# A change to a kernel

A Trainium2 kernel in Tile. Each change is traced through the code before it is run; then its result is given, and at the end why.

## The inputs

From the reference program:

~~~python
D_MODEL = 1024
BATCH = 1
SEQ = 512
DEPTH = 1
DEC_BATCH = 1
DEC_SEQ = 32
PAST_LEN = 512
CHUNK = 64
D_MIX = D_MODEL
RET_WIDTH = D_MIX // 2
RET_HEADS = 4
RET_DK = RET_WIDTH // RET_HEADS
RET_DV = RET_WIDTH // RET_HEADS
RET_ROPE_BASE = 10000.0
ATT_WIDTH = D_MIX - RET_WIDTH
ATT_HEADS = 8
ATT_DH = ATT_WIDTH // ATT_HEADS
ATT_ROT = ATT_DH // 4
IDX_HEADS = 8
IDX_DH = 64
IDX_ROT = IDX_DH // 4
TOPK_MAX = 256
ROPE_THETA = 500000.0
Q_BLOCK = 128
D_FF = 2816
LN_EPS = 1e-5
ALPHA = (2.0 * DEPTH) ** 0.25
BETA = (8.0 * DEPTH) ** -0.25
NEG = -1e30
IN_SIZES = (RET_WIDTH, RET_WIDTH, RET_HEADS * RET_DV, RET_HEADS * RET_DV,
            ATT_WIDTH, ATT_WIDTH, ATT_WIDTH, IDX_HEADS * IDX_DH, IDX_DH, IDX_HEADS)
IN_BETA = (1.0, 1.0, BETA, 1.0, 1.0, 1.0, BETA, 1.0, 1.0, 1.0)
D_IN = sum(IN_SIZES)
kernel_name = "hybrid_retention_dsa_streaming_encoder_step"
F32 = jnp.float32
_drawn_inputs = setup_inputs
def setup_inputs(seed: int = 0) -> dict:
    key = jax.random.key(seed)
    ks = jax.random.split(key, 32)
    nrm = jax.random.normal
    d_in_scale = jnp.asarray(np.concatenate([np.full((s,), b, np.float32) for s, b in zip(IN_SIZES, IN_BETA)]))
    return {
        'x_prompt': nrm(ks[0], (BATCH, SEQ, D_MODEL), F32),
        'x_sample': nrm(ks[1], (DEC_BATCH, DEC_SEQ, D_MODEL), F32),
        'c_prompt': nrm(ks[2], (BATCH, D_MODEL), F32),
        'c_sample': nrm(ks[3], (DEC_BATCH, D_MODEL), F32),
        'cache_k': nrm(ks[4], (DEPTH, DEC_BATCH, PAST_LEN, ATT_HEADS, ATT_DH), F32),
        'cache_v': nrm(ks[5], (DEPTH, DEC_BATCH, PAST_LEN, ATT_HEADS, ATT_DH), F32),
        'cache_idx_k': nrm(ks[6], (DEPTH, DEC_BATCH, PAST_LEN, IDX_DH), F32),
        'state_ret': nrm(ks[7], (DEPTH, DEC_BATCH, RET_HEADS, RET_DK, RET_DV), F32),
        'w_cond': nrm(ks[8], (DEPTH, D_MODEL, 9 * D_MODEL), F32) * (0.1 * D_MODEL ** -0.5),
        'b_cond': nrm(ks[9], (DEPTH, 9 * D_MODEL), F32) * 0.01,
        'ffn1_w_gate': nrm(ks[10], (DEPTH, D_MODEL, D_FF), F32) * D_MODEL ** -0.5,
        'ffn1_w_up': nrm(ks[11], (DEPTH, D_MODEL, D_FF), F32) * D_MODEL ** -0.5,
        'ffn1_w_down': nrm(ks[12], (DEPTH, D_FF, D_MODEL), F32) * (BETA * D_FF ** -0.5),
        'ln1_g': 1.0 + 0.02 * nrm(ks[13], (DEPTH, D_MODEL), F32),
        'ln1_b': 0.02 * nrm(ks[14], (DEPTH, D_MODEL), F32),
        'w_in': nrm(ks[15], (DEPTH, D_MODEL, D_IN), F32) * (D_MODEL ** -0.5) * d_in_scale,
        'w_out': nrm(ks[16], (DEPTH, D_MIX, D_MODEL), F32) * (BETA * D_MIX ** -0.5),
        'ln2_g': 1.0 + 0.02 * nrm(ks[17], (DEPTH, D_MODEL), F32),
        'ln2_b': 0.02 * nrm(ks[18], (DEPTH, D_MODEL), F32),
        'ffn2_w_gate': nrm(ks[19], (DEPTH, D_MODEL, D_FF), F32) * D_MODEL ** -0.5,
        'ffn2_w_up': nrm(ks[20], (DEPTH, D_MODEL, D_FF), F32) * D_MODEL ** -0.5,
        'ffn2_w_down': nrm(ks[21], (DEPTH, D_FF, D_MODEL), F32) * (BETA * D_FF ** -0.5),
        'ln3_g': 1.0 + 0.02 * nrm(ks[22], (DEPTH, D_MODEL), F32),
        'ln3_b': 0.02 * nrm(ks[23], (DEPTH, D_MODEL), F32),
    }
def setup_inputs(seed=0):
    import zlib
    import numpy as np
    out = dict(_drawn_inputs(seed))
    spreads = {}
    factors = {'ln2_g': 2.846, 'ln2_b': 2.875, 'ln3_g': 2.819, 'ln3_b': 2.91}
    for name, (base, spread) in spreads.items():
        noise = np.random.default_rng([zlib.crc32(name.encode()), seed]).standard_normal(out[name].shape)
        drawn = base * np.exp(spread * noise) if base else spread * noise
        out[name] = __import__('jax').numpy.asarray(drawn.astype(out[name].dtype))
    for name, factor in factors.items():
        out[name] = (out[name] * factor).astype(out[name].dtype)
    return out
~~~

## The kernel

This version passes the check below. Parts that the changes do not touch are left out, as marked.

~~~python
import math
from contextlib import ExitStack
import numpy as np
import concourse.bass as bass
import concourse.tile as tile
from concourse import mybir
from concourse._compat import with_exitstack
F32 = mybir.dt.float32
FR = mybir.dt.float32r
I32 = mybir.dt.int32
AF = mybir.ActivationFunctionType
ALU = mybir.AluOpType
NOSYNC = mybir.DependencyInfo(mybir.DependencyClass.NoSync, mybir.DependencyReason.DATA)
P = 128
D = 1024
ND = D // P
TP = 512
TS = 32
T = TP + TS
HT = T // 2
FF = 2816
NF = FF // P
ALPHA = 2.0 ** 0.25
EPS = 1e-5
NEG = -1e30
MARK = -3.4e38
GAM = [1.0 - 2.0 ** (-5.0 - h) for h in range(4)]
HALVES = ((0, HT), (HT, T))
SEGS = ((((0, HT), 0),), (((HT, TP), 0), ((TP, T), 1)))
DOWN_G = ((0, 8), (8, 15), (15, 22))
AHEAD = 3
SEVEN = (4, 14)
@with_exitstack
def encoder_layer_kernel(ctx, tc, xT, cT, wc1, w_e, w_cond, b_condT, lnp, w_gu1, w_dn1, w_in, w_out, w_gu2, w_dn2,
                         ckT, cv, cikT, s0, cmat, ropes, dec, csm,
                         yT, akT, avT, ikT, st_p, st_s):
    nc = tc.nc
    ctx.enter_context(nc.allow_low_precision("operands are split exactly into two float32r parts"))
    const = ctx.enter_context(tc.tile_pool(name="const", bufs=1))
    up = ctx.enter_context(tc.tile_pool(name="up", bufs=35))
    wr = ctx.enter_context(tc.tile_pool(name="wr", bufs=3))
    wh = ctx.enter_context(tc.tile_pool(name="wh", bufs=5))
    sp = ctx.enter_context(tc.tile_pool(name="sp", bufs=4))
    sm = ctx.enter_context(tc.tile_pool(name="sm", bufs=4))
    pp = ctx.enter_context(tc.tile_pool(name="pp", bufs=4, space=bass.MemoryType.PSUM))
    def unit(name, dt=F32):
        return up.tile([P, 2, T], dt, name=name, tag="u")
    def scr(name, shape=None, dt=F32):
        return sp.tile(shape or [P, T], dt, name=name, tag="s", bufs=4)
    def half_scr(name, shape=None):
        return sp.tile(shape or [P, HT], F32, name=name, tag="t", bufs=4)
    def bank(tag, name):
        return pp.tile([P, 512], F32, name=name, tag=tag, bufs=dict(a=3, l=2, t=2, o=1)[tag])
    last = {}
    def ordered(kind, r):
        if kind in last:
            tc.add_manual_dep(r.ins, last[kind], NOSYNC, reason="order of issue")
        last[kind] = r.ins.name
    def load(*a):
        ordered("load", nc.sync.dma_start(*a))
    def mm(*a, **kw):
        ordered("pe", nc.tensor.matmul(*a, **kw))
    def turned(*a):
        ordered("pe", nc.tensor.transpose(*a))
# ... lines 65 to 67 left out
    def resume(job, base):
        n = next(job, None)
        if n is not None:
            jobs.append((base + n, job))
    def spawn(job):
        resume(job, now[0] + 1)
    def tick():
        now[0] += 1
        due = [j for t, j in jobs if t <= now[0]]
        jobs[:] = [x for x in jobs if x[0] > now[0]]
        for job in due:
            resume(job, now[0])
    c_sb = const.tile([P, ND, 2], F32, name="c_sb")
    load(c_sb, cT)
    cm = const.tile([P, 3 * P], F32, name="cm")
    ident, ones, sel = cm[:, 0:P], cm[:, P:2 * P], cm[:, 2 * P:]
    bc = const.tile([P, 72], F32, name="bc")
    modT = const.tile([P, 2, 72], F32, name="modT")
    lp = const.tile([P, 6, ND], F32, name="lp")
    cz = const.tile([P, ND, 32], F32, name="cz")
    nc.vector.memset(cz, 0.0)
    ct = const.tile([P, ND, 2], F32, name="ct")
# ... lines 90 to 92 left out
    def mod(r, m):
        return modT[:, r, 8 * m:8 * m + 8]
    def fetch_w(src, n, name):
        raw = wr.tile([P, ND, P], F32, name=f"wr_{name}", tag="wr")
        load(raw[:, :n, :], src)
        return raw
    def split_w(raw, n, name, lo_eng=None, pool=None, pin=False, src=None):
        if pool is None:
            hl = wh.tile([P, 2, ND, P], FR, name=f"wh_{name}", tag="wh")
            hi, lo = hl[:, 0], hl[:, 1]
        else:
            hi, lo = (pool.tile([P, ND, P], FR, name=f"wu_{name}", tag="u") for _ in range(2))
        c = nc.scalar.copy(hi[:, :n, :], raw[:, :n, :])
        if "relu" in last:
            tc.add_manual_dep(c.ins, last.pop("relu"), NOSYNC, reason="order of issue")
# ... lines 108 to 115 left out
        return hi, lo
    def mm3(ps, hl, k, act, a, b, start, stop):
        hi, lo = hl
        mm(ps, hi[:, k, :], act[:, 0, a:b], start=start, stop=False)
        mm(ps, hi[:, k, :], act[:, 1, a:b], start=False, stop=False)
        mm(ps, lo[:, k, :], act[:, 0, a:b], start=False, stop=stop)
    stream = []
    split = []
    fetched = []
    def fetch_ahead():
        src, cnt, kw = stream[len(fetched)]
        fetched.append(fetch_w(src, cnt, "w"))
    def ensure(n):
        while len(split) < n and stream and stream[0]:
            if not fetched:
                fetch_ahead()
            src, cnt, kw = stream.pop(0)
            split.append(split_w(fetched.pop(0), cnt, "w", src=src, **kw))
    def next_w(ahead=AHEAD):
        ensure(1 + ahead)
        return split.pop(0)
    def queue_w(src, n=ND, **kw):
        stream.append((src, n, kw))
    def new_h(name):
        return [unit(f"{name}{d}", FR) for d in range(ND)]
    def k_outer(accs, act, i, step=2):
        a, b = HALVES[i]
        for k in range(ND):
            for hl, ps in accs:
                mm3(ps, hl, k, act[k], a, b, k == 0, k == ND - 1)
            if k % step == step - 1:
                tick()
    def ffn_mm(st, h, which, i, tag=None):
        hls, banks = st
        if hls[which] is None:
            hls[which] = next_w()
        a, b = HALVES[i]
        ps = bank(tag or ("a" if which == 0 else "lt"[i]), f"gu{which}_{i}")[:, :HT]
        for k in range(ND):
            mm3(ps, hls[which], k, h[k], a, b, k == 0, k == ND - 1)
        banks[which, i] = ps
        tick()
    def ffn_act(st, hid, i):
        a, b = HALVES[i]
        pg, pu = st[1][0, i], st[1][1, i]
        t = half_scr("tnh")
        nc.scalar.activation(t, pg, AF.Tanh, scale=0.5)
        nc.vector.scalar_tensor_tensor(t, t, 1.0, pg, op0=ALU.add, op1=ALU.mult)
        nc.vector.tensor_tensor(t, t, pu, op=ALU.mult)
        nc.scalar.copy(hid[:, 0, a:b], t)
        nc.vector.tensor_tensor(hid[:, 1, a:b], t, hid[:, 0, a:b].bitcast(F32), op=ALU.subtract)
    def ffn_up(h, hid):
        st = [None, None], {}
        for which in range(2):
            for i in range(2):
                ffn_mm(st, h, which, i)
        for i in range(2):
            ffn_act(st, hid, i)
    def xv(xr, d):
        return xr[d // 2][:, d % 2, :]
    def proj_residual(act, xr, coef, order, finish, need=(), ahead={}, final=None):
        last = order[-1][2] - 1
        hls, banks, left = {}, {}, {}
        Q = scr("Q", [P, 2, HT])
        S = scr("S", [P, 2, HT])
        def shift(i):
            a, b = HALVES[i]
            Si, Qi = S[:, i], Q[:, i]
            nc.vector.tensor_add(Si, xv(xr, 0)[:, a:b], xv(xr, 1)[:, a:b])
            nc.vector.tensor_add(Si, Si, xv(xr, 2)[:, a:b])
            nc.vector.tensor_add(Si, Si, xv(xr, 3)[:, a:b])
            pr = sp.tile([P, HT], FR, name="shr", tag="t", bufs=4)
            nc.scalar.copy(pr, Si)
            yield 2
            pc = bank("t", "shp")
            mm(pc[:, :HT], onesr, pr, start=True, stop=True)
            c = half_scr("shc")
            nc.scalar.copy(c, pc[:, :HT])
            cb = c.unsqueeze(1).to_broadcast([P, 2, HT])
            for j in range(4):
                nc.vector.tensor_tensor(xr[j][:, :, a:b], xr[j][:, :, a:b], cb, op=ALU.subtract)
            nc.vector.scalar_tensor_tensor(Si, c, -4.0, Si, op0=ALU.mult, op1=ALU.add)
            for d in range(4):
                xe = xv(xr, d)[:, a:b]
                if d == 0:
                    nc.scalar.activation(Qi, xe, AF.Square)
                else:
                    t = half_scr("sq")
                    nc.scalar.activation(t, xe, AF.Square)
                    nc.vector.tensor_add(Qi, Qi, t)
            for d in waiting[i]:
                gather(d, i)
            waiting[i] = None
        waiting = [[], []]
        def gather(d, i):
            a, b = HALVES[i]
            x = xv(xr, d)
            t = half_scr("sq")
            nc.scalar.activation(t, x[:, a:b], AF.Square)
            nc.vector.tensor_add(S[:, i], S[:, i], x[:, a:b])
            nc.vector.tensor_add(Q[:, i], Q[:, i], t)
        for d, k0, k1, i in order:
# ... lines 218 to 239 left out
            if d > 3 and (d, i) != final:
                if waiting[i] is None:
                    gather(d, i)
                else:
                    waiting[i].append(d)
            if d == 7:
                spawn(finish(i, S, Q))
            tick()
    def ln_half(xr, S, Q, i, final=False):
# ... lines 249 to 261 left out
        y = sp.tile([P, HT], F32, name="lny", tag="rs", bufs=2)
        nc.scalar.activation(z, pm[:, :HT], AF.Square)
        m = half_scr("lnm")
        nc.scalar.copy(m, pm[:, :HT])
        def centre(j, mean=m, eng=nc.vector):
            x = xr[j][:, :, a:b]
            return eng.tensor_tensor(x, x, mean[:, :HT].unsqueeze(1).to_broadcast([P, 2, HT]), op=ALU.subtract)
# ... lines 269 to 284 left out
        return y, centre
    def ln_to_h(xr, G, B, name, first, gap):
        hn = []
        rs = [None, None]
        def finish(i, S, Q):
            yield 1
            rs[i], centre = ln_half(xr, S, Q, i)
            if i == 0:
                yield 3
                hn.extend(new_h(name))
            a0 = HALVES[i][0]
            for d in range(ND):
                if i == 0 and d == first:
                    yield gap
                if d % 2 == 0 and d:
                    centre(d // 2)
                x, h = xv(xr, d), hn[d]
                t = half_scr("ht")
                for (a, b), r in SEGS[i]:
                    u = t[:, a - a0:b - a0]
                    nc.vector.scalar_tensor_tensor(u, x[:, a:b], G[r][:, d:d + 1], rs[i][:, a - a0:b - a0],
                                                   op0=ALU.mult, op1=ALU.mult)
                    nc.scalar.activation(h[:, 0, a:b], u, AF.Identity, bias=B[r][:, d:d + 1])
                    nc.vector.scalar_tensor_tensor(h[:, 1, a:b], u, B[r][:, d:d + 1], h[:, 0, a:b].bitcast(F32),
                                                   op0=ALU.add, op1=ALU.subtract)
        return hn, rs, finish
    def residual_next(xr, rs, al, j):
        for i, (a, b) in enumerate(HALVES):
            rb = rs[i].unsqueeze(1).to_broadcast([P, 2, HT])
            tc.keep_in_program_order(nc.gpsimd.tensor_tensor(xr[j][:, :, a:b], xr[j][:, :, a:b], rb, op=ALU.mult))
        for d in (2 * j, 2 * j + 1):
            tc.keep_in_program_order(nc.scalar.activation(xv(xr, d), xv(xr, d), AF.Identity, bias=al[1][:, d:d + 1],
                                                          scale=al[0][:, d:d + 1]))
    def small(name):
        return const.tile([P, ND], F32, name=name)
    def mod_consts(n, msh, msc, lg, lb):
        G, B = [], []
        for r in range(2):
            g, bb = small(f"G{n}{r}"), small(f"B{n}{r}")
            nc.vector.tensor_scalar(g, mod(r, msc), 1.0, None, op0=ALU.add)
            nc.vector.tensor_mul(bb, g, lb)
            nc.vector.tensor_add(bb, bb, mod(r, msh))
            nc.vector.tensor_mul(g, g, lg)
            G.append(g)
            B.append(bb)
        return G, B
    def gate_coef(n, m, c):
        out = []
        for r in range(2):
            g = small(f"C{n}{r}")
            nc.vector.tensor_scalar(g, mod(r, m), c, c, op0=ALU.mult, op1=ALU.add)
            out.append(g)
        return out
    def alpha_ln(n, lg, lb):
        ag, ab = small(f"ag{n}"), small(f"ab{n}")
        nc.vector.tensor_scalar(ag, lg, ALPHA, None, op0=ALU.mult)
        nc.vector.tensor_scalar(ab, lb, ALPHA, None, op0=ALU.mult)
        return ag, ab
    DN = [(d, *g, i) for d in range(6) for g in DOWN_G for i in range(2)]
    DN += [(6, 0, 8, 0), (6, 0, 8, 1), (6, 8, 15, 0), (6, 15, 22, 0)] + [(7, *g, 0) for g in DOWN_G]
    DN += [(6, *g, 1) for g in ((8, 12), (12, 15), (15, 18), (18, 22))] + [(7, *g, 1) for g in DOWN_G]
    OUT = [(d, 0, 8, i) for i in range(2) for d in range(ND)]
    def queue_ffn(w_gu, w_dn, first):
        for f in range(2, NF):
            if first or not SEVEN[0] <= f <= SEVEN[1]:
                for which in range(2):
                    eng = None
                    if f == 2 and first:
                        eng = (nc.gpsimd, nc.vector)[which]
                    elif not first and (f == SEVEN[1] + 1 or f > SEVEN[1] and which == 0):
                        eng = nc.vector
                    queue_w(w_gu[f - 2 if first else f, which], lo_eng=eng, pin=first and 2 * f + which < 4 + AHEAD)
            elif f == SEVEN[0]:
                stream.append(None)
        for d in range(ND):
            for k0, k1 in DOWN_G:
                queue_w(w_dn[d][:, k0:k1, :], k1 - k0)
    queue_ffn(w_gu1, w_dn1, True)
    for c in range(4):
        queue_w(w_in[c], lo_eng=nc.gpsimd if c else nc.vector, pool=up)
    for c in [4] + [17 + hh + 4 * j for hh in range(4) for j in range(3)] + [
            5 + c + 4 * j for c in range(4) for j in range(3)] + [29, 30, 31, 32]:
        queue_w(w_in[c])
    for d in range(ND):
        queue_w(w_out[d], lo_eng=nc.vector if d % 2 else None, pool=up if d > 3 else None)
    for which in range(2):
        queue_w(w_gu2[0, which], pool=up)
    queue_w(w_gu2[1, 0])
    queue_w(w_gu2[1, 1], pool=up)
    queue_ffn(w_gu2, w_dn2, False)
    xr = [unit(f"xr{j}") for j in range(4)]
    h = new_h("h1_")
    g1 = const.tile([P, 2, ND], F32, name="g1")
    ACC = ((0, 0, 0, "a"), (0, 0, 1, "a"), (0, 1, 0, "a"), (0, 1, 1, "o"), (1, 0, 0, "t"), (1, 0, 1, "t"), (1, 1, 0, "l"),
# ... lines 379 to 381 left out
    def catch_up(n, top):
        f, which, i, tag = ACC[n]
        banks = sts[f][1]
        a, b = HALVES[i]
        if top > done[n] and done[n] == 0:
            banks[which, i] = bank(tag, "gu_e")[:, :HT]
        while done[n] < top:
            k = done[n]
            mm3(banks[which, i], early[k], 2 * f + which, h[k], a, b, k == 0, k == ND - 1)
            done[n] += 1
    wcs, raws, early = [], [], []
    def early_loads(d):
        for q in range(2):
            wcs.append(up.tile([P, 4, 256], F32, name="wc1", tag="u"))
            load(wcs[-1], wc1[d, q])
        if d == 0:
            load(cm, cmat)
            load(bc, b_condT)
            load(lp, lnp)
        load(xv(xr, d), xT[d])
        raws.append(scr("we_raw", [P, 4, P]))
        load(raws[-1], w_e[d])
    def pinned(r):
        tc.keep_in_program_order(r)
    def split_early(d):
        hl = up.tile([P, 2, 4, P], FR, name="we", tag="u")
        pinned(nc.scalar.copy(hl[:, 0], raws[d]))
        nc.vector.tensor_tensor(hl[:, 1], raws[d], hl[:, 0].bitcast(F32), op=ALU.subtract)
        early.append((hl[:, 0], hl[:, 1]))
    def c1_part(pc, d, q):
        w = wcs[2 * d + q]
        for k in range(4):
            for e in range(2):
                j = 2 * (k % 2) + e
                mm(pc[32 * j:32 * j + 32, 0:P], cz[:, 4 * q + k, :], w[:, k, P * e:P * e + P],
                   start=(q == 0 and k < 2), stop=(q == 1 and k > 1), tile_position=(0, 32 * j), skip_group_check=True)
# ... lines 418 to 422 left out
    def spin(n):
        for _ in range(n):
            mm(idle[:, 0:256], zeros[:, 0, 0:P], zeros[:, 0, 0:256], start=True, stop=True)
# ... lines 426 to 461 left out
    onesr = const.tile([P, P], FR, name="onesr")
    nc.vector.tensor_scalar(onesr, ones, 2.0, None, op0=ALU.mult)
    def cond_done(m, acc):
        red = sm.tile([P, 2, 32], F32, name="red", tag="red", bufs=2)
        for r in range(2):
            for j in range(2):
                yield 1
                tr = scr("ctr", [P, 512])
                nc.vector.transpose(tr, acc[r][:, 512 * j:512 * j + 512])
                nc.vector.tensor_reduce(red[:, r, 16 * j:16 * j + 16], tr.rearrange("p (j k) -> p j k", k=32),
                                        axis=mybir.AxisListType.X, op=ALU.add)
        yield 1 if m < 6 else 4
        pc = bank("o", "cc")
        mm(pc[:, 0:64], sel, red.rearrange("p r j -> p (r j)"), start=True, stop=True)
        v = pc[:, 0:64].rearrange("p (r d g) -> p g r d", r=2, g=4)
        for g in range(4):
            rows = slice(32 * g, 32 * g + 32)
            nc.vector.tensor_tensor(modT[rows, :, 8 * m:8 * m + 8], v[rows, g],
                                    bc[rows, 8 * m:8 * m + 8].unsqueeze(1).to_broadcast([32, 2, 8]), op=ALU.add)
        flags.add(("mod", m))
    def cond(*parts):
        n = 0
        for m, pace in parts:
            acc = [up.tile([P, 1024], F32, name=f"ca{m}_{r}", tag="u") for r in range(2)]
            for d in range(ND):
                w = up.tile([P, 1024], F32, name=f"wc{m}_{d}", tag="u")
                load(w, w_cond[d * P:(d + 1) * P, 1024 * m:1024 * m + 1024])
                for r in range(2):
                    c = cz[:, d, r:r + 1]
                    if d == 0:
                        nc.vector.tensor_scalar(acc[r], w, c, None, op0=ALU.mult)
                    else:
                        nc.vector.scalar_tensor_tensor(acc[r], w, c, acc[r], op0=ALU.mult, op1=ALU.add)
                n += 1
                yield pace[n % len(pace)]
            spawn(cond_done(m, acc))
    def known(*ms):
        assert all(("mod", m) in flags for m in ms), ms
    def scaled_residual():
        yield 12
        for j in range(4):
            r = nc.gpsimd.tensor_scalar(xr[j], xr[j], ALPHA, 0.0, op0=ALU.mult, op1=ALU.add)
            tc.add_manual_dep(r.ins, last["pe"], NOSYNC, reason="pace")
            yield 4
    hid = []
    for f in range(NF):
        hid.append(unit("hid", FR))
        if f < 2:
            for i in range(2):
                ffn_act(sts[f], hid[f], i)
        else:
            ffn_up(h, hid[f])
        if f == 1:
            spawn(scaled_residual())
            spawn(cond(*((m, (2, 2, 2, 3)) for m in (2, 3, 4, 5))))
    known(2, 3, 4, 5)
    spawn(cond((6, (2, 2, 3)), (7, (2, 2, 3))))
    C1 = gate_coef(1, 2, 0.25)
    al1 = alpha_ln(1, lp[:, 0, :], lp[:, 1, :])
    al2 = alpha_ln(2, lp[:, 2, :], lp[:, 3, :])
    G2, B2 = mod_consts(2, 3, 4, lp[:, 0, :], lp[:, 1, :])
    h, rs, fin = ln_to_h(xr, G2, B2, "h2_", 4, 1)
    proj_residual(hid, xr, C1, DN, fin, ahead={(6, 15): 7, (7, 0): 6, (7, 8): 5, (7, 15): 4})
    known(6, 7)
    C2 = gate_coef(2, 5, 1.0)
    G3, B3 = mod_consts(3, 6, 7, lp[:, 2, :], lp[:, 3, :])
    xd = nc.dram_tensor("x_spill", [4, P, 2 * T], F32, kind="Internal").ap()
    def project(evac):
        hl = next_w()
        for i, (a, b) in enumerate(HALVES):
            ps = bank("a", "in")[:, :HT]
            for k in range(ND):
                mm3(ps, hl, k, h[k], a, b, k == 0, k == ND - 1)
            evac(ps, a, b)
            tick()
    SWAP = [q_ ^ 8 for q_ in range(32)]
    def taken(zs):
        def evac(ps, a, b):
            nc.scalar.copy(zs[:, a:b], ps)
        return evac
    ROT = slice(48, 80)
    def rope_gather(rp, slot, z):
        nc.sync.dma_start(rp[32 * slot:32 * slot + 32, 0, :], z[ROT])
    def rope_turn(rp, *zs):
        r = rp[0:32 * len(zs)]
        behind(behind(nc.vector.stream_shuffle(r[:, 1, :], r[:, 0, :], SWAP), "evac"), "norm")
        nc.vector.tensor_mul(r, r, tabA[0:32 * len(zs)])
        nc.vector.tensor_add(r[:, 0, :], r[:, 0, :], r[:, 1, :])
        for slot, z in enumerate(zs):
            nc.sync.dma_start(z[ROT], rp[32 * slot:32 * slot + 32, 0, :])
    def project_full(out):
        sw = scr("sw")
        def evac(ps, a, b):
            nc.scalar.copy(sw[0:64, a:b], ps[64:128])
            last["swap"] = nc.scalar.copy(sw[64:128, a:b], ps[0:64]).ins.name
            last["evac"] = nc.vector.tensor_mul(out[:, a:b], ps, tabR[:, 0, a:b]).ins.name
        project(evac)
        nc.gpsimd.tensor_mul(sw, sw, tabR[:, 1, :])
        nc.gpsimd.tensor_add(out, out, sw)
    def own(s):
        return slice(64 * s, 64 * s + 64)
    def parts(dst, src):
        behind(nc.scalar.copy(dst[:, 0, 0:TP], src[:, 0:TP]), "swap")
        r = nc.vector.tensor_tensor(dst[:, 1, 0:TP], src[:, 0:TP], dst[:, 0, 0:TP].bitcast(F32), op=ALU.subtract)
        return behind(r, "evac")
    def behind(r, kind):
        if kind in last:
            tc.add_manual_dep(r.ins, last[kind], NOSYNC, reason="pace")
        return r
    def pair_products(places, items):
        for i, (q, k, t) in enumerate(items):
            L = P * (t + 1)
            for n, (e, f) in enumerate(((0, 0), (0, 1), (1, 0))):
                for s in range(2):
                    mm(places[s][i][:, :L], q[own(s), e, t * P:(t + 1) * P], k[own(s), f, 0:L], start=(n == 0),
                       stop=(n == 2), skip_group_check=True)
    hls = [next_w(0) for c in range(4)]
# ... lines 579 to 597 left out
        for c, (_, ps) in enumerate(accs):
# ... lines 599 to 611 left out
    ISC = (8.0 ** -0.5) * (64.0 ** -0.5)
# ... lines 613 to 629 left out
    def index_query(c):
        q = qs[c]
        st = unit("iqs", FR)
        parts(st, q)
        for s in range(2):
            hh = 2 * c + s
            nc.gpsimd.tensor_copy(iqz[own(s), 32 * hh:32 * hh + 32], q[own(s), TP:T])
        iq.append(st)
# ... lines 638 to 655 left out
    def indexer():
# ... lines 657 to 660 left out
        for t, c in ((1, 0), (2, 0), (1, 2), (2, 1), (2, 2), (2, 3), (3, 0), (3, 1), (3, 2), (3, 3)):
            L = P * (t + 1)
# ... lines 663 to 700 left out
    def topk():
        for t, rate in ((1, 2), (2, 2), (3, 2), ('s', 1)):
# ... lines 703 to 705 left out
            for n in range(17 if t == 's' else 16):
                m8 = sm.tile([P, 8], F32, name="m8", tag="m8")
# ... lines 708 to 712 left out
            if t != 's':
                L = P * (t + 1)
# ... lines 715 to 718 left out
    def spill():
        yield 3
        for j in range(4):
            nc.sync.dma_start(xd[j], xr[j].rearrange("p a t -> p (a t)"))
    spawn(spill())
    def value_chunk(V, vsm, out, flag):
        z = scr("vz")
        def evac(ps, a, b):
            nc.scalar.copy(z[:, a:b], ps)
        def turn():
            yield 1
            pt = bank("t", "vt")
            for t in range(4):
                turned(pt[:, t * P:(t + 1) * P], z[:, t * P:(t + 1) * P], ident)
            nc.scalar.copy(V, pt)
            pt = bank("t", "vts")
            turned(pt[0:32, 0:P], z[:, TP:T], ident)
            nc.vector.tensor_copy(vsm, pt[0:32, 0:P])
            yield 1
            flags.add(flag)
# ... lines 739 to 741 left out
        spawn(turn())
    def wait_for(*need):
        while not flags.issuperset(need):
            yield 1
    ret = [unit(f"ret{j}") for j in range(2)]
    def retention(hh):
# ... lines 748 to 764 left out
        V = vu[:, 0, 0:512]
# ... lines 766 to 768 left out
        def tk(x, t):
            return x[:, t * P:(t + 1) * P]
# ... lines 771 to 829 left out
    def head_norm(parts):
        n = len(parts)
        stt = sm.tile([P, n, 6], F32, name="bst", tag="bst")
        mv = sm.tile([P, n, 2], F32, name="bmv", tag="bmv")
        w = sm.tile([P, 3, n], F32, name="hnw", tag="hnw")
# ... lines 835 to 841 left out
        for _ in range(3):
# ... lines 843 to 848 left out
    def softmax_rows(Pt, mx):
        nm = sm.tile([P, 1], F32, name="nm", tag="nm")
        nc.vector.tensor_scalar(nm, mx, -0.125, None, op0=ALU.mult)
        l = sm.tile([P, 1], F32, name="l", tag="l")
        nc.scalar.activation(Pt, Pt, AF.Exp, bias=nm, scale=0.125, accum_out=l)
        rl = sm.tile([P, 1], F32, name="rl", tag="rl")
        nc.vector.reciprocal(rl, l)
        nc.vector.tensor_scalar(Pt, Pt, rl, None, op0=ALU.mult)
    def masked(Pt, ps, bias, mx):
        nc.vector.tensor_tensor_reduce(out=Pt, in0=ps, in1=bias, scale=1.0, scalar=-3.0e38, op0=ALU.add, op1=ALU.max,
                                       accum_out=mx)
    Vs, stacks = {}, {}
    def pair_inputs(c):
        qk = unit("aqk")
        k, q = qk[:, 0, :], qk[:, 1, :]
        st = [unit("aqs", FR), unit("aks", FR)]
        V = unit("aV")
# ... lines 866 to 869 left out
        def roped():
            yield 0
            rope_turn(rp, k, q)
            nc.sync.dma_start(akT[c], k)
            yield 1
            parts(st[1], k)
            nc.gpsimd.tensor_copy(kn, k[:, TP:T])
            parts(st[0], q)
            for s in range(2):
                nc.gpsimd.tensor_copy(qz[own(s), 32 * s:32 * s + 32], q[own(s), TP:T])
            yield 1
            flags.add(("stack", c))
# ... lines 882 to 889 left out
    def mixed_part(m, src, a, b):
        nc.scalar.copy(mixed[m][:, 0, a:b], src)
        nc.vector.tensor_tensor(mixed[m][:, 1, a:b], src, mixed[m][:, 0, a:b].bitcast(F32), op=ALU.subtract)
    def sample_attention(g):
        yield from wait_for(("pair", 2 * g + 1))
        ck = unit("ck")
        load(ck[:, :, 0:512], ckT[2 * g:2 * g + 2].rearrange("c p t -> p c t"))
        cvt = up.tile([P, 4, 256], F32, name="cvt", tag="u")
# ... lines 898 to 911 left out
        mx = sm.tile([P, 2], F32, name="mx2", tag="mx2")
        masked(Pt[:, 0:512], ps, work['s'][:, 0:512], mx[:, 0:1])
        masked(Pt[:, 512:544], p2[:, 0:32], work['s'][:, 512:544], mx[:, 1:2])
        m = sm.tile([P, 1], F32, name="mxs", tag="mx")
# ... lines 916 to 922 left out
        PT = pu[:, 1, 0:512]
# ... lines 924 to 941 left out
    def attention():
        GROUPS = (((0, 0, P), (1, P, 3 * P)), ((2, 0, 3 * P),), ((3, 0, TP),))
# ... lines 944 to 946 left out
        def logits(c, n):
            pair = [bank("l", "lg") for s in range(2)]
            pair_products([[ps[:, a:b] for t, a, b in GROUPS[n]] for ps in pair],
                          [(*stacks[c], t) for t, a, b in GROUPS[n]])
            for s, ps in enumerate(pair):
                pus[c, n, s] = unit("Pu")
            for t, a, b in GROUPS[n]:
                for s, ps in enumerate(pair):
                    Pt = pus[c, n, s][:, 0, a:b]
                    mx = sm.tile([P, 1], F32, name="mx", tag="mx")
                    masked(Pt, ps[:, a:b], work[t], mx)
                    softmax_rows(Pt, mx)
        def turn(c, n):
            L = GROUPS[n][-1][2]
            for s in range(2):
                pu = pus[c, n, s]
                pt = bank("t", "pt")
                for a in range(0, L, P):
                    turned(pt[:, a:a + P], pu[:, 0, a:a + P], ident)
                nc.scalar.copy(pu[:, 1, :L], pt[:, :L])
# ... lines 967 to 1004 left out
    def reload():
        for j in range(4):
            load(xr[j].rearrange("p a t -> p (a t)"), xd[j])
        yield 5
        for d in range(ND):
            x = xv(xr, d)
            for i, (a, b) in enumerate(HALVES):
                behind(nc.vector.scalar_tensor_tensor(x[:, a:b], x[:, a:b], al1[0][:, d:d + 1], rs1[i], op0=ALU.mult,
                                                      op1=ALU.mult), "pe")
            nc.scalar.activation(x, x, AF.Identity, bias=al1[1][:, d:d + 1])
            yield 1
# ... lines 1016 to 1023 left out
        def gated(ps, a, b):
            t = half_scr("rgt")
            nc.scalar.activation(t, ps, AF.Tanh, scale=0.5)
            nc.vector.scalar_tensor_tensor(t, t, 1.0, ps, op0=ALU.add, op1=ALU.mult)
            nc.vector.tensor_mul(t, t, rt[:, a:b])
            mixed_part(hh, t, a, b)
# ... lines 1030 to 1032 left out
    h, rs, fin = ln_to_h(xr, G3, B3, "h3_", 3, 4)
    proj_residual(mixed, xr, C2, OUT, fin, [("sample", 1)], ahead={(d, 0): min(5, 11 - d) for d in range(ND)})
    hid = [unit("hid", FR), unit("hid", FR)]
# ... lines 1036 to 1051 left out
    def plain_blocks():
        yield 1
        for n in range(4):
            ensure(n + 1)
            yield 2
    spawn(plain_blocks())
    for i in range(2):
        if i:
            spawn(activation_sums())
        for f in range(2):
            for which in range(2):
                sts[f][1][which, i] = bank(("aaao", "lltt")[i][2 * f + which], "gu_e")[:, :HT]
        k_outer([(sts[f][0][w], sts[f][1][w, i]) for f in range(2) for w in range(2)], h, i)
        for f in range(2):
            ffn_act(sts[f], hid[f], i)
    def put_by():
        yield 6
        for j in range(4):
            load(xd[j], xr[j].rearrange("p a t -> p (a t)"))
    def bring_back():
        yield 0
        xs = [unit(f"xs{j}") for j in range(4)]
        for j in range(4):
            load(xs[j].rearrange("p a t -> p (a t)"), xd[j])
        yield 3
        for j in range(4):
            residual_next(xs, rs, al2, j)
            yield 1
        back.extend(xs)
    back = []
    pin = tc.keep_in_program_order
    LO, HI = slice(0, 4), slice(4, 8)
    raw_g, raw_u, Wg, Wu, Wg2, Wu2 = {}, {}, {}, {}, {}, {}
    def load_gate(f):
        raw_g[f] = fetch_w(w_gu2[f, 0], ND, "g")
    def load_up(f):
        raw_u[f] = up.tile([P, ND, P], F32, name="wr_u", tag="u")
        load(raw_u[f], w_gu2[f, 1])
    def negated(hi, lo, src):
        pin(nc.scalar.mul(lo, hi.bitcast(F32), -1.0))
        nc.gpsimd.dma_start(lo, src, accum_op=ALU.add)
    def make_gate(f):
        Wg[f] = wh.tile([P, 2, ND, P], FR, name="wh_g", tag="wh")
        pin(nc.scalar.copy(Wg[f][:, 0], raw_g[f]))
        negated(Wg[f][:, 0], Wg[f][:, 1], w_gu2[f, 0])
    def make_up(f, n):
        if n == 0:
            Wu[f] = up.tile([P, 2, 4, P], FR, name="wh_u", tag="u")
            pin(nc.scalar.copy(Wu[f][:, 0], raw_u[f][:, HI]))
        else:
            negated(Wu[f][:, 0], Wu[f][:, 1], w_gu2[f, 1][:, HI])
    def weight_sums(f):
        a11, a12, a21, a22 = (r[f][:, s] for r in (raw_g, raw_u) for s in (LO, HI))
        for o, x, y, op in ((a22, a21, a22, ALU.add), (a21, a11, a21, ALU.subtract), (a11, a22, a11, ALU.subtract),
                            (a12, a12, a11, ALU.subtract)):
            pin(nc.vector.tensor_tensor(o, x, y, op=op))
    def split_sums(f, W, raw):
        W[f] = wh.tile([P, 2, ND, P], FR, name="wh_s", tag="wh")
        pin(nc.scalar.copy(W[f][:, 0], raw[f]))
        pin(nc.vector.tensor_tensor(W[f][:, 1], raw[f], W[f][:, 0].bitcast(F32), op=ALU.subtract))
    def product(ps, W, w0, act, k0, i, start, stop):
        a, b = HALVES[i]
        for k in range(4):
            for n, (x, y) in enumerate(((0, 0), (0, 1), (1, 0))):
                mm(ps, W[:, x, w0 + k, :], act[k0 + k][:, y, a:b], start=start and not k and not n,
                   stop=stop and k == 3 and n == 2, skip_group_check=True)
    def snapshot(ps, name):
        s = half_scr(name)
        pin(nc.scalar.copy(s, ps))
        return s
    first7, last7 = SEVEN
    A, s1 = {}, {}
    def begin(f):
        A[f] = bank("a", "pA")[:, :HT]
        product(A[f], Wg[f], 0, h, 0, 0, True, True)
    pending = []
    def finish_block(n):
        if pending:
            t, u, hid = pending[0]
            flat = t.rearrange("p a t -> p (a t)")
            if n == 0:
                pin(nc.vector.tensor_tensor(t, t, u, op=ALU.mult))
            elif n == 1:
                pin(nc.scalar.copy(hid[:, 0], flat))
            else:
                pin(nc.vector.tensor_tensor(hid[:, 1], flat, hid[:, 0].bitcast(F32), op=ALU.subtract))
                pending.clear()
    def gated(t, g):
        pin(nc.vector.scalar_tensor_tensor(t, t, 1.0, g, op0=ALU.add, op1=ALU.mult))
    def seven(f, hid):
        t, u = scr("tnh", [P, 2, HT]), scr("up", [P, 2, HT])
        more = f < last7
        if f + 2 <= last7:
            make_gate(f + 2)
        else:
            ensure(len(split) + 1)
        if f + 3 <= last7:
            load_gate(f + 3)
        else:
            fetch_ahead()
        if f + 2 <= last7:
            load_up(f + 2)
        C = bank("l", "pC")[:, :HT]
        product(C, Wg[f], 4, h, 4, 0, True, True)
        pin(nc.vector.tensor_tensor(u[:, 0], s1.pop(f), C, op=ALU.add))
        finish_block(0)
        pin(nc.scalar.activation(t[:, 0], u[:, 0], AF.Tanh, scale=0.5))
        gated(t[:, 0], u[:, 0])
        if more:
            make_up(f + 1, 0)
        tick()
        product(A[f], Wg2[f], 0, sums, 4, 1, False, True)
        s2 = snapshot(A[f], "s2")
        if more:
            weight_sums(f + 1)
            make_up(f + 1, 1)
        finish_block(1)
        B = bank("t", "pB")[:, :HT]
        product(B, Wu2[f], 0, sums, 0, 1, True, True)
        tick()
        product(A[f], Wu2[f], 4, sums, 0, 0, False, True)
        s4 = snapshot(A[f], "s4")
        pin(nc.vector.tensor_tensor(u[:, 1], s4, B, op=ALU.add))
        if more:
            begin(f + 1)
            split_sums(f + 1, Wg2, raw_g)
            s1[f + 1] = snapshot(A[f + 1], "s1")
        else:
            ensure(len(split) + 1)
            ffn_mm(plain, h, 0, 0)
        finish_block(2)
        tick()
        product(A[f], Wg2[f], 4, h, 4, 1, False, True)
        if more:
            split_sums(f + 1, Wu2, raw_u)
        pin(nc.scalar.activation(t[:, 1], A[f], AF.Tanh, scale=0.5))
        gated(t[:, 1], A.pop(f))
        product(B, Wu[f], 0, sums, 4, 0, False, True)
        pin(nc.vector.tensor_tensor(u[:, 0], s2, B, op=ALU.add))
        pending.append((t, u, hid))
        if not more:
            for n in range(3):
                finish_block(n)
        tick()
    plain = [None, None], {}
    def pass_bar():
        assert stream.pop(0) is None
    spawn(put_by())
    for f in range(2, NF):
        hid.append(unit("hid", FR))
        if f == first7 - 2:
            load_gate(first7)
            load_up(first7)
        if f == first7 - 1:
            load_gate(first7 + 1)
            load_up(first7 + 1)
            load_gate(first7 + 2)
        if first7 <= f <= last7:
            if f == first7:
                pass_bar()
            seven(f, hid[f])
            continue
        st = plain if f == last7 + 1 else ([None, None], {})
        for which in range(2):
            for i in range(2):
                if (which, i) not in st[1]:
                    ffn_mm(st, h, which, i)
                if f == first7 - 2 and which == 0:
                    if i == 0:
                        make_gate(first7)
                    else:
                        make_up(first7, 0)
                        make_up(first7, 1)
                if f == first7 - 1:
                    if which == 0 and i == 1:
                        weight_sums(first7)
                    if which == 1 and i == 0:
                        split_sums(first7, Wg2, raw_g)
                        split_sums(first7, Wu2, raw_u)
                        make_gate(first7 + 1)
        for i in range(2):
            ffn_act(st, hid[f], i)
        if f == first7 - 1:
            begin(first7)
            s1[first7] = snapshot(A[first7], "s1")
        if f == last7 + 1:
            spawn(cond((8, (1, 2))))
        if f == 19:
            spawn(bring_back())
    xr = back
    assert len(xr) == 4
    known(8)
    C3 = gate_coef(3, 8, 0.25)
    def finish_out(i, S, Q):
        a, b = HALVES[i]
        if i == 0:
            yield 1
        y, centre = ln_half(xr, S, Q, i, i == 1)
        yb = y.unsqueeze(1).to_broadcast([P, 2, HT])
        xs = [xr[j][:, :, a:b] for j in range(4)]
        for j in range(4):
            if j and i == 0:
                centre(j)
            nc.vector.tensor_tensor(xs[j], xs[j], yb, op=ALU.mult)
        for d in range(ND):
            x = xs[d // 2][:, d % 2]
            g, bb = lp[:, 4, d:d + 1], lp[:, 5, d:d + 1]
            if d in ((5, 7), (3, 5, 7))[i]:
                r = nc.vector.tensor_scalar(x, x, g, bb, op0=ALU.mult, op1=ALU.add)
            else:
                r = nc.scalar.activation(x, x, AF.Identity, bias=bb, scale=g)
            tc.keep_in_program_order(r)
            if d < 2 or i and d > 5:
                (nc.scalar if i and d == 7 else nc.sync).dma_start(yT[d][:, a:b], x)
            elif d % 2:
                nc.sync.dma_start(yT[d - 1:d + 1].rearrange("d p t -> p d t")[:, :, a:b], xs[d // 2])
    proj_residual(hid, xr, C3, DN, finish_out, final=(7, 1))
    while jobs:
        tick()
_OUTS = [((ND, P, T), "float32"), ((4, P, T), "float32"), ((4, P, T), "float32"), ((64, T), "float32"),
# ... lines 1272 to 1276 left out
    def cs(rot, base):
        inv = (f(1.0) / (f(base) ** (np.arange(0, rot, 2, dtype=f) / f(rot)))).astype(f)
        ang = pos[:, None] * inv[None, :]
        return np.cos(ang).T, np.sin(ang).T
# ... lines 1281 to 1303 left out
def _pair_rows():
    r = np.arange
    return np.concatenate([r(16, 64), r(0, 16), r(64, 128)])
def _in_columns():
    r = np.arange
    ik, iw = r(4096, 4160), r(4160, 4168)
    cols = [np.concatenate([ik[_pair_rows()[:64]], iw, ik[:56]])]
    for base in (3584, 2560, 2048, 3072, 0, 512, 1024, 1536):
        rows = _pair_rows() if base in (3584, 2560, 2048) else r(P)
        cols += [base + P * c + rows for c in range(4)]
    return cols
def kernel(x_prompt, x_sample, c_prompt, c_sample, cache_k, cache_v, cache_idx_k, state_ret,
# ... lines 1316 to 1319 left out
    A = np.asarray
    rows = _pair_rows()
    cmat, dec, csm = _consts()
    def blocks(w):
        w = A(w)
        k, n = w.shape[0] // P, w.shape[1] // P
        return w.reshape(k, P, n, P).transpose(2, 1, 0, 3)
    def gate_up(g, u):
        return np.stack([blocks(g[0]), blocks(u[0])], axis=1)
    win, wc = A(w_in)[0], A(w_cond)[0]
# ... lines 1330 to 1352 left out
    for name, a in ins.items():
        a = np.ascontiguousarray(a)
        arrays[f"in_{name}"] = a
        args.append(nc.dram_tensor(f"in_{name}", a.shape, mybir.dt.from_np(a.dtype), kind="ExternalInput").ap())
    for i, (shape, dtype) in enumerate(_OUTS):
        args.append(nc.dram_tensor(f"out_{i}", shape, mybir.dt.from_np(np.dtype(dtype)), kind="ExternalOutput").ap())
# ... lines 1359 to 1363 left out
    back = np.argsort(rows)
# ... lines 1365 to 1371 left out
~~~

## The check

Each version is built for the chip and then run in the instruction-level simulator with its race detector on. The run must end, and the outputs must be finite and agree with the reference within bounds. A version can fail by a data race, a semaphore race, a deadlock, NaN or inf, wrong values, a read of memory that it has not written, or a refusal by the build. The simulator fills memory that was never written with NaN and refuses most reads of bytes that still belong to an earlier tile. Tile gives a tile its slot at its first write; tiles of one tag take their slots in the order in which the code first writes them, while other ready work may be reordered; a deadlock over slots is found when the kernel is built.

## Change 1, to the kernel above

~~~diff
--- before.py
+++ after.py
@@ -29,7 +29,8 @@
 SEGS = ((((0, HT), 0),), (((HT, TP), 0), ((TP, T), 1)))
 DOWN_G = ((0, 8), (8, 15), (15, 22))
 AHEAD = 3
-SEVEN = (4, 14)
+SEVEN = (4, NF - 1)
+WHOLE = 8
 @with_exitstack
 def encoder_layer_kernel(ctx, tc, xT, cT, wc1, w_e, w_cond, b_condT, lnp, w_gu1, w_dn1, w_in, w_out, w_gu2, w_dn2,
                          ckT, cv, cikT, s0, cmat, ropes, dec, csm,
@@ -173,9 +174,9 @@
             ffn_act(st, hid, i)
     def xv(xr, d):
         return xr[d // 2][:, d % 2, :]
-    def proj_residual(act, xr, coef, order, finish, need=(), ahead={}, final=None):
+    def proj_residual(act, xr, coef, order, finish, need=(), ahead={}, final=None, begun=None):
         last = order[-1][2] - 1
-        hls, banks, left = {}, {}, {}
+        hls, banks = begun or ({}, {})
         Q = scr("Q", [P, 2, HT])
         S = scr("S", [P, 2, HT])
         def shift(i):
@@ -348,17 +349,15 @@
         for f in range(2, NF):
             if first or not SEVEN[0] <= f <= SEVEN[1]:
                 for which in range(2):
-                    eng = None
-                    if f == 2 and first:
-                        eng = (nc.gpsimd, nc.vector)[which]
-                    elif not first and (f == SEVEN[1] + 1 or f > SEVEN[1] and which == 0):
-                        eng = nc.vector
+                    eng = (nc.gpsimd, nc.vector)[which] if f == 2 and first else None
                     queue_w(w_gu[f - 2 if first else f, which], lo_eng=eng, pin=first and 2 * f + which < 4 + AHEAD)
             elif f == SEVEN[0]:
                 stream.append(None)
-        for d in range(ND):
-            for k0, k1 in DOWN_G:
-                queue_w(w_dn[d][:, k0:k1, :], k1 - k0)
+        groups = [(d, *g) for d in range(ND) for g in DOWN_G]
+        if not first:
+            groups[:6] = [(d, *g) for g in DOWN_G for d in range(2)]
+        for d, k0, k1 in groups:
+            queue_w(w_dn[d][:, k0:k1, :], k1 - k0, lo_eng=None if first or d > 1 else nc.vector)
     queue_ffn(w_gu1, w_dn1, True)
     for c in range(4):
         queue_w(w_in[c], lo_eng=nc.gpsimd if c else nc.vector, pool=up)
@@ -495,6 +494,21 @@
                 n += 1
                 yield pace[n % len(pace)]
             spawn(cond_done(m, acc))
+    def cond_ahead(m, pace):
+        ws = [up.tile([P, 1024], F32, name=f"wc{m}_{d}", tag="u") for d in range(ND)]
+        for d in range(ND):
+            load(ws[d], w_cond[d * P:(d + 1) * P, 1024 * m:1024 * m + 1024])
+        yield 1
+        acc = [up.tile([P, 1024], F32, name=f"ca{m}_{r}", tag="u") for r in range(2)]
+        for d in range(ND):
+            for r in range(2):
+                c = cz[:, d, r:r + 1]
+                if d == 0:
+                    nc.vector.tensor_scalar(acc[r], ws[d], c, None, op0=ALU.mult)
+                else:
+                    nc.vector.scalar_tensor_tensor(acc[r], ws[d], c, acc[r], op0=ALU.mult, op1=ALU.add)
+            yield pace[d % len(pace)]
+        spawn(cond_done(m, acc))
     def known(*ms):
         assert all(("mod", m) in flags for m in ms), ms
     def scaled_residual():
@@ -523,6 +537,7 @@
     h, rs, fin = ln_to_h(xr, G2, B2, "h2_", 4, 1)
     proj_residual(hid, xr, C1, DN, fin, ahead={(6, 15): 7, (7, 0): 6, (7, 8): 5, (7, 15): 4})
     known(6, 7)
+    spawn(cond_ahead(8, (1, 2)))
     C2 = gate_coef(2, 5, 1.0)
     G3, B3 = mod_consts(3, 6, 7, lp[:, 2, :], lp[:, 3, :])
     xd = nc.dram_tensor("x_spill", [4, P, 2 * T], F32, kind="Internal").ap()
@@ -1069,16 +1084,13 @@
         for j in range(4):
             load(xd[j], xr[j].rearrange("p a t -> p (a t)"))
     def bring_back():
-        yield 0
-        xs = [unit(f"xs{j}") for j in range(4)]
+        yield 1
         for j in range(4):
-            load(xs[j].rearrange("p a t -> p (a t)"), xd[j])
-        yield 3
+            load(xr[j].rearrange("p a t -> p (a t)"), xd[j])
+        yield 1
         for j in range(4):
-            residual_next(xs, rs, al2, j)
-            yield 1
-        back.extend(xs)
-    back = []
+            residual_next(xr, rs, al2, j)
+            yield 1
     pin = tc.keep_in_program_order
     LO, HI = slice(0, 4), slice(4, 8)
     raw_g, raw_u, Wg, Wu, Wg2, Wu2 = {}, {}, {}, {}, {}, {}
@@ -1124,21 +1136,36 @@
     def begin(f):
         A[f] = bank("a", "pA")[:, :HT]
         product(A[f], Wg[f], 0, h, 0, 0, True, True)
-    pending = []
+    pending, flat, begun = [], {}, ({}, {})
+    def split_hid(f, n):
+        if n == 1:
+            nc.scalar.copy(hid[f][:, 0], flat[f])
+        else:
+            nc.vector.tensor_tensor(hid[f][:, 1], flat[f], hid[f][:, 0].bitcast(F32), op=ALU.subtract)
+    def first_down():
+        hl = next_w(1)
+        for k in range(8):
+            begun[0][0, k] = hl, k
+        begun[1][0, 0] = bank("a", "dn0")
+        for k in range(8):
+            mm3(begun[1][0, 0][:, :HT], hl, k, hid[k], 0, HT, k == 0, False)
     def finish_block(n):
         if pending:
-            t, u, hid = pending[0]
-            flat = t.rearrange("p a t -> p (a t)")
+            t, u, f = pending[0]
+            if f >= WHOLE:
+                pin(nc.vector.tensor_tensor(flat[f].rearrange("p (a t) -> p a t", a=2), t, u, op=ALU.mult))
+                pending.clear()
+                return
+            flat[f] = t.rearrange("p a t -> p (a t)")
             if n == 0:
                 pin(nc.vector.tensor_tensor(t, t, u, op=ALU.mult))
-            elif n == 1:
-                pin(nc.scalar.copy(hid[:, 0], flat))
             else:
-                pin(nc.vector.tensor_tensor(hid[:, 1], flat, hid[:, 0].bitcast(F32), op=ALU.subtract))
-                pending.clear()
+                split_hid(f, n)
+                if n == 2:
+                    pending.clear()
     def gated(t, g):
         pin(nc.vector.scalar_tensor_tensor(t, t, 1.0, g, op0=ALU.add, op1=ALU.mult))
-    def seven(f, hid):
+    def seven(f):
         t, u = scr("tnh", [P, 2, HT]), scr("up", [P, 2, HT])
         more = f < last7
         if f + 2 <= last7:
@@ -1177,8 +1204,7 @@
             split_sums(f + 1, Wg2, raw_g)
             s1[f + 1] = snapshot(A[f + 1], "s1")
         else:
-            ensure(len(split) + 1)
-            ffn_mm(plain, h, 0, 0)
+            first_down()
         finish_block(2)
         tick()
         product(A[f], Wg2[f], 4, h, 4, 1, False, True)
@@ -1188,16 +1214,12 @@
         gated(t[:, 1], A.pop(f))
         product(B, Wu[f], 0, sums, 4, 0, False, True)
         pin(nc.vector.tensor_tensor(u[:, 0], s2, B, op=ALU.add))
-        pending.append((t, u, hid))
+        pending.append((t, u, f))
         if not more:
-            for n in range(3):
-                finish_block(n)
+            finish_block(0)
         tick()
-    plain = [None, None], {}
-    def pass_bar():
-        assert stream.pop(0) is None
     spawn(put_by())
-    for f in range(2, NF):
+    for f in range(2, first7):
         hid.append(unit("hid", FR))
         if f == first7 - 2:
             load_gate(first7)
@@ -1206,16 +1228,10 @@
             load_gate(first7 + 1)
             load_up(first7 + 1)
             load_gate(first7 + 2)
-        if first7 <= f <= last7:
-            if f == first7:
-                pass_bar()
-            seven(f, hid[f])
-            continue
-        st = plain if f == last7 + 1 else ([None, None], {})
+        st = [None, None], {}
         for which in range(2):
             for i in range(2):
-                if (which, i) not in st[1]:
-                    ffn_mm(st, h, which, i)
+                ffn_mm(st, h, which, i)
                 if f == first7 - 2 and which == 0:
                     if i == 0:
                         make_gate(first7)
@@ -1231,15 +1247,23 @@
                         make_gate(first7 + 1)
         for i in range(2):
             ffn_act(st, hid[f], i)
-        if f == first7 - 1:
-            begin(first7)
-            s1[first7] = snapshot(A[first7], "s1")
-        if f == last7 + 1:
-            spawn(cond((8, (1, 2))))
-        if f == 19:
-            spawn(bring_back())
-    xr = back
-    assert len(xr) == 4
+    assert stream.pop(0) is None
+    begin(first7)
+    s1[first7] = snapshot(A[first7], "s1")
+    for f in range(first7, NF):
+        if f < WHOLE:
+            hid.append(unit("hid", FR))
+        else:
+            if f % 2 == 0:
+                pair = unit("flat")
+            flat[f] = pair[:, f % 2, :]
+        seven(f)
+    for f in range(WHOLE, NF):
+        hid.append(unit("hid", FR))
+        for n in (1, 2):
+            split_hid(f, n)
+    xr = [unit(f"xs{j}") for j in range(4)]
+    spawn(bring_back())
     known(8)
     C3 = gate_coef(3, 8, 0.25)
     def finish_out(i, S, Q):
@@ -1265,7 +1289,8 @@
                 (nc.scalar if i and d == 7 else nc.sync).dma_start(yT[d][:, a:b], x)
             elif d % 2:
                 nc.sync.dma_start(yT[d - 1:d + 1].rearrange("d p t -> p d t")[:, :, a:b], xs[d // 2])
-    proj_residual(hid, xr, C3, DN, finish_out, final=(7, 1))
+    down = [(d, *g, i) for g in DOWN_G for d in range(2) for i in range(2)]
+    proj_residual(hid, xr, C3, down[1:] + DN[12:], finish_out, final=(7, 1), begun=begun)
     while jobs:
         tick()
 _OUTS = [((ND, P, T), "float32"), ((4, P, T), "float32"), ((4, P, T), "float32"), ((64, T), "float32"),
~~~

### Trace

1. The hunks, in order.
- `SEVEN = (4, NF - 1)` gives last7 = 21; `WHOLE = 8` is new.
- `proj_residual` takes `begun`; `hls, banks = begun or ({}, {})`; the name `left` is no longer bound.
- `queue_ffn`: the second FFN queues gate/up weights only for f = 2, 3. The first six down groups are reordered and get `lo_eng=nc.vector`. Tags wr, wh.
- `cond_ahead`: eight `ws` tiles and two `acc` tiles of tag u, [128, 1024] fp32.
- `spawn(cond_ahead(8, (1, 2)))` moves m = 8 to just after the first FFN.
- `bring_back` loads into the global `xr`.
- `split_hid`, `first_down` (PSUM tag a), and `finish_block` writing `flat[f]` for f ≥ 8.
- In `seven`, `first_down()` replaces `ffn_mm(plain, ...)`, and the last trip calls `finish_block(0)`.
- The loops are split; `flat` pairs and late `hid` tiles have tag u; `xr` is rebound.
- The last `proj_residual` gets `down[1:] + DN[12:]`.

2. Is `left` still needed? Lines 218 to 239 of `proj_residual` are left out. The diff is complete and has no hunk there, so that body is unchanged. If it used `left`, tracing would stop with a name error; the printed lines do not use it. The same unseen body decides `start`, `stop` and when `next_w` is called.

3. Does the weight stream match its consumers? After the `None`: (0,0,8), (1,0,8), (0,8,15), (1,8,15), (0,15,22), (1,15,22), then d = 2..7. `first_down` takes (0,0,8). `down[1:]` runs (0,0,8,1), (1,0,8,0), (1,0,8,1), (0,8,15,0), and so on, which is the same order. `DN[12:]` starts at d = 2, as each d < 6 has six entries. `begun[0][0, k] = hl, k` and `begun[1][0, 0]` supply the skipped entry; the key format cannot be checked against the unseen body.

4. `ensure` and `fetch_ahead` at the end of `seven`. At f = 19, `f + 3 <= 21` fails and `fetch_ahead` fetches group 0. At f = 20, `ensure` splits group 0 and group 1 is fetched. At f = 21, group 1 is split and group 2 fetched. `next_w(1)` needs two in `split`, finds two, and pops group 0. The `None` is popped after f = 3, and `ensure` had drained the four weights of f = 2, 3 up to that bar, so the assert holds.

5. Tag wh, 5 slots, at f = 21. Live at entry: Wg[21], Wg2[21], Wu2[21], group 0. Group 1 is the fifth. Wg[20] was last read in trip 20 (`begin(20)` earlier, `product(C, Wg[f], 4, ...)`), and Wg2[20], Wu2[20] also in trip 20. Five tiles fit five slots.

6. PSUM tag a, 3 banks. In trip 21, A[21] is live and `dn0` is a second tile; two live tiles of a pool take different banks. The first matmul has `start = k == 0`. `dn0` stays open over (0,0,8,1) and (1,0,8,0), (1,0,8,1), so four accumulators for d = 0, 1 are open together until the group (15,22). The tags of the other three banks are chosen in the unseen lines. If all four came from tag a, the fourth would wait for a release that needs later matmuls, in the `pe` order. In the old `DN` the open set was (d,0), (d,1), and at the end (6,0), (6,1), (7,0): never more than three. The printed `dict(a=3, ...)` equals that three, but the tag choice is not printed, so this stays open.

7. Are hid[0..7] written before `first_down`? Block 7 is pending after trip 7. In trip 8, `finish_block(0)`, `(1)`, `(2)` see f = 7 < 8 and multiply, copy and subtract into `hid[7]`, appended at f = 7. The reads in trip 21 are covered.

8. Who writes `flat[f]`? Block 8 is pending in trip 9; `finish_block(0)` writes `flat[8] = pair[:, 0, :]` and clears `pending`. Block 9 is written in trip 10 through `flat[9]`, half 1 of the same pair, bound at f = 9. Block 20 is written in trip 21, and block 21 by the closing `finish_block(0)`. The view [128, 2, 272] matches `t` and `u`. All three operands are fp32 SBUF from partition 0 on VectorE.

9. Tag u, 35 slots, during `seven`. A middle trip f holds: h 8, hid 8, pairs written so far, `sums`, raw_u two or three, Wu two. `product` indexes `sums` 0..7, so up to 8 tiles; their tag is in lines left out. The passing code at f = 14 held h 8, hid up to 14 written, the same sums, raw_u and Wu. The new code at f = 19 holds hid 8 plus pairs for 8..18, which is 6: also 14. At f = 21 it holds 8 + 7 = 15, with raw_u[21] already consumed and no further `load_up`. The peak stays level.

10. Tag u after `seven`. h and sums are released after trip 21. Live: hid[0..7] 8 and pairs 7, so 15. Each `hid[f]` adds one and every second one frees a pair: the end is 22 hid and no pair. The four `xs` make 26. None of these first writes waits on a later instruction. hid[8] is first written by a ScalarE copy whose slot, at worst, comes from h, last read by matmuls of trip 21 that depend on nothing later.

11. Is `xr` restored before its first read? `spawn` runs to `yield 1` with base now+1, so the loads come at now+2. `yield 1` gives `residual_next` j = 0 at now+3, then j = 1, 2, 3 at now+4, +5, +6. One tick passes per entry of `order`. In `down[1:]`, group (15,22) begins at index 7: d = 0, i = 0 completes in the eighth entry, after seven ticks. All four are traced before. The closure reads the rebound `xr`. `xd` was written by `put_by`, and Tile tracks that dependency by access. `rs` and `al2` are unchanged.

12. `cond_ahead(8)`. Its eight loads are traced at spawn, joining the `load` chain, while tag u holds h2 8, xr 4, the four `pool=up` weights 8 tiles: 20, plus 8 and 2 is 30. The 22 first-FFN `hid` tiles free as their matmuls finish, and those matmuls precede in program order. The tiles allocated in lines 579 to 660 are left out, so the total cannot be formed; `ws[d]` frees only at the paced VectorE operations, and five slots remain by the printed count. `cond_done` takes bank o and four scratch tiles of tag s, each written and read within one resume. `cz` is written long before, and `known(8)` is met early.

13. Scratch lifetimes. `t` of tag s (4 slots) now frees earlier for f ≥ 8. `Q` and `S` follow after trip 21, with at most two of `t`, `u` live.

14. Weighing. No fault follows from the printed lines. The open risks are slot deadlocks decided in unseen code: four accumulators in step 6 and tag u in step 12. The riskiest new access is the read of the late-loaded `xr`, closed by the tick count against `down = [(d, *g, i) for g in DOWN_G for d in range(2) for i in range(2)]`. The forecast is a pass, with a build-time deadlock as the likeliest alternative.

Verdict before the run: it passes the check (chance of passing: 52 in 100).

### Result

The version passed the check.

## Why change 1 passed

A near version read memory that it had not written, or went out of bounds:

~~~text
RuntimeError: Attempt to read data for sbuf tensor wh_w_12331 (id: 1209) accessed memory that's potentially conflicting with
  - wh_s_12171 (line 1119, id: 1193)
~~~

From that version to this one:

~~~diff
--- before.py
+++ after.py
@@ -354,7 +354,9 @@
             elif f == SEVEN[0]:
                 stream.append(None)
-        for d in range(ND):
-            for k0, k1 in DOWN_G:
-                queue_w(w_dn[d][:, k0:k1, :], k1 - k0, lo_eng=None if first or d > 1 else nc.vector)
+        groups = [(d, *g) for d in range(ND) for g in DOWN_G]
+        if not first:
+            groups[:6] = [(d, *g) for g in DOWN_G for d in range(2)]
+        for d, k0, k1 in groups:
+            queue_w(w_dn[d][:, k0:k1, :], k1 - k0, lo_eng=None if first or d > 1 else nc.vector)
     queue_ffn(w_gu1, w_dn1, True)
     for c in range(4):
~~~

The riskiest place is the match between the order in which the second FFN's down weights are queued and the order in which `proj_residual` consumes them. `next_w` pops in queue order, and `split_w` copies only `hi[:, :n, :]`, with n = 8, 7, 7 for the groups of `DOWN_G`.

The new list `down` runs group by group over d = 0, 1. After `first_down` has taken (0,0,8), the next new block it needs is (1,0,8). The line `groups[:6] = [(d, *g) for g in DOWN_G for d in range(2)]` queues exactly that.

The near version queued by d, so its second block was (0,8,15), loaded with `k1 - k0` = 7. Consumed as the 8-row group (1,0,8), its row 7 had never been written under `wh_w`. Those bytes of the tag wh slot still belonged to an earlier `wh_s` tile from `split_sums`, the pair that the message names. The read is likely the first matmul with k = 7, in the unprinted body of `proj_residual`. The kernel before the change was safe because `DN` and its queue both ran by d.

The rule comes from the code: queue order must equal consumption order. The refusal of an earlier tile's bytes is the simulator's. The near version on a chip: not run; it would multiply by mismatched weights.

The trace in hindsight. Step 3 decided it, by matching the queue against `down[1:] + DN[12:]`.

Step 5 holds: after `begin(21)` in trip 20, `product(C, Wg[f], 4, ...)` still reads Wg[21] in trip 21, so the count of five stands. Step 6 is false in "open set ... at the end (6,0), (6,1), (7,0)": (6,0) closes at (6,15,22,0) before (7,0) opens, so the old maximum was two, not three. Step 9 is false in "the same sums, raw_u and Wu" and in "The peak stays level": f = 14 was the old last trip, with no raw_u live and only Wu[14], while the new trip 19 holds raw_u[20], raw_u[21], Wu[19] and Wu[20] beside its 14 tiles. That is 18 against an old peak of 16 in `seven`, h and sums aside.

Steps 2, 6, 9 and 12 rested on left-out lines. The pass settles the `left` name, the `begun` key format, the four open accumulators and the tag u slots in the build.

To carry over. When a change reorders the consumers of a queued weight stream, list the queue and the pops side by side with each block's row count. Blocks of 8 and 7 rows make a mismatch read rows that were never written where a 7-row block is consumed as an 8-row one.
